# A change to a kernel

A Trainium2 kernel in raw Bass. Each change is traced through the code before it is run; then its result is given, and at the end why.

## The inputs

From the reference program:

~~~python
D_MODEL = 1024
BATCH = 1
SEQ = 1024
DEPTH = 1
CHUNK = 64
Q_BLOCK = 128
MLA_HEADS = 8
QK_NOPE_DIM = 64
QK_ROPE_DIM = 32
QK_HEAD_DIM = QK_NOPE_DIM + QK_ROPE_DIM
V_HEAD_DIM = 64
Q_LORA_RANK = 256
KV_LORA_RANK = 128
ROPE_THETA = 10000.0
CONV_WIDTH = D_MODEL // 2
CONV_KERNEL = 31
N_BRANCHES = 2
N_GROUPS = 4
EXPERTS_PER_GROUP = 8
N_EXPERTS = N_GROUPS * EXPERTS_PER_GROUP
TOP_K_IN_GROUP = 2
EXPERT_FF = 256
EPS = 1e-6
IN_SIZES = (Q_LORA_RANK, KV_LORA_RANK, QK_ROPE_DIM, 2 * CONV_WIDTH, N_BRANCHES * D_MODEL)
IN_COLS = sum(IN_SIZES)
IN_SPLITS = tuple(int(v) for v in np.cumsum(IN_SIZES)[:-1])
kernel_name = "hybrid_mla_conformer_hiermoe_block"
~~~

The reference program's inputs, by name, type and shape:

~~~text
x: float32 [1, 1024, 1024]
positions: int32 [1, 1024]
g_mix: float32 [1, 1024]
w_in: float32 [1, 1024, 3488]
g_q_lora: float32 [1, 256]
w_uq: float32 [1, 256, 768]
g_kv_lora: float32 [1, 128]
w_ukv: float32 [1, 128, 1024]
g_qk_q: float32 [1, 96]
g_qk_k: float32 [1, 96]
w_o_mla: float32 [1, 512, 1024]
w_dw: float32 [1, 31, 512]
b_dw: float32 [1, 512]
g_conv_ln: float32 [1, 512]
b_conv_ln: float32 [1, 512]
w_conv_out: float32 [1, 512, 1024]
b_gates: float32 [1, 2048]
w_out: float32 [1, 1024, 1024]
g_ffn: float32 [1, 1024]
w_group_router: float32 [1, 1024, 4]
b_group_router: float32 [1, 4]
w_expert_router: float32 [1, 1024, 32]
b_expert_router: float32 [1, 32]
w_e_gate: float32 [1, 32, 1024, 256]
w_e_up: float32 [1, 32, 1024, 256]
w_e_down: float32 [1, 32, 256, 1024]
~~~

## The kernel

This version passes the check below. Parts that the changes do not touch are left out, as marked.

~~~python
import concourse.bass as bass
from concourse import mybir
from contextlib import ExitStack
F32 = mybir.dt.float32
F32R = mybir.dt.float32r
BF16 = mybir.dt.bfloat16
I32 = mybir.dt.int32
U32 = mybir.dt.uint32
ALU = mybir.AluOpType
ACT = mybir.ActivationFunctionType
AX = mybir.AxisListType
P = 128
D = 1024
T = 1024
NTILE = T // P
KD = D // P
HEADS, NOPE, ROPE, VD = 8, 64, 32, 64
QK = NOPE + ROPE
HALF = ROPE // 2
QL, KVL = 256, 128
DOWN = QL + KVL + ROPE
CW = 512
NC = CW // P
TAPS = 31
PAD = TAPS - 1
NG, EPG, FF = 4, 8, 256
NE = NG * EPG
EPS = 1e-6
CHUNK = 64
MASKED = -1e30
THETA = 10000.0
OVB = 2 * T // P
MAXB = OVB + NE
SLOTS = 4
DSLOTS = 3
NBT = MAXB + SLOTS
NTAB = 64
GLU_UNITS = 2 * NC
GATE_UNITS = 2 * D // P
IN_UNITS = GLU_UNITS + GATE_UNITS
OUT_UNITS = D // P
TAPS_PER_UNIT = 7
LO_SPLIT = 5
LN_UNIT = 20
def build(nc, x, positions, g_mix, w_in, g_q_lora, w_uq, g_kv_lora, w_ukv, g_qk_q, g_qk_k,
# ... lines 46 to 48 left out
    K = 1024
    base = (nc.sbuf_base + 127) // 128 * 128
    at = {"top": base}
    def place(name, shape, dt, offset):
        return nc.alloc_sbuf_tensor_at(name, shape, dt, offset=offset)
    def room(nbytes):
        o = at["top"]
        at["top"] += (nbytes + 31) // 32 * 32
        assert at["top"] <= nc.sbuf_usable_end, at["top"]
        return o
    def small(name, shape, dt=F32):
        n = 2 if dt == BF16 else 4
        for s in shape[1:]:
            n *= s
        return place(name, shape, dt, room(n))
    R1 = room(64 * K)
    R2 = room(64 * K)
# ... lines 66 to 78 left out
    UW = T + PAD
    up = [place(f"up{c}", [P, UW], F32, o) for c, o in enumerate((R3 + 16 * K, R3 + 20 * K + 256, R2 + 48 * K, R2 + 56 * K))]
    sg = place("sg", [P, T], F32, R3 + 25 * K)
    QTO = room(8 * K)
# ... lines 83 to 110 left out
    wgu_raw = place("wgu_raw", [P, SLOTS, 2, KD, FF], F32, R2)
    wed_raw = place("wed_raw", [P, DSLOTS, 2, D], F32, R3)
    wgu_hi = [place(f"wgu_hi{i}", [P, 2, KD, FF], F32R, R1 + 16 * K * i) for i in range(2)]
    wgu_lo = [place(f"wgu_lo{i}", [P, 2, KD, FF], F32R, o) for i, o in enumerate((R1 + 32 * K, R6 + 8 * K))]
# ... lines 115 to 117 left out
    ONO = room(2 * K)
    On = place("On", [P, HEADS * VD], F32, ONO)
    QDO = room(NTILE * DOWN * 4)
# ... lines 121 to 130 left out
    mrow = small("mrow", [1, 2, P], BF16)
    before = small("before", [P, P], BF16)
    ones_b = small("ones_b", [P, P], BF16)
    one_row = small("one_row", [1, P])
    vecs = place("vecs", [48, P], F32, R6 + 14 * K)
    V_GM, V_BG, V_BD, V_GL, V_BL, V_GQ, V_GK, V_NQ, V_NK = 0, 8, 24, 28, 32, 36, 38, 39, 40
    NV = 41
# ... lines 138 to 157 left out
    rinv = small("rinv", [P, HEADS])
    wr = place("wr", [P, KD, NG + NE], F32, R6)
    br = place("br", [1, NG + NE], F32, R6 + 2 * K)
    lg = place("lg", [P, NTILE, NG], F32, R6 + 3 * K)
    le = place("le", [P, NTILE, NE], F32, R6 + 4 * K)
    pen = place("pen", [P, NG], F32, R6 + 3 * K + 128)
    tg = place("tg", [P, NTILE, NG], F32, R6 + 3 * K + 256)
    te = place("te", [P, NE], F32, R6 + 3 * K + 384)
    ab = small("ab", [P, NTILE + 1, NE], BF16)
# ... lines 167 to 189 left out
    ohbt = place("ohbt", [P, 2 * NTILE, NBT], F32R, R6 + 20 * K)
    down4 = small("down4", [P, NG])
    down32 = small("down32", [P, NE])
    io7 = small("io7", [P, 7])
# ... lines 194 to 212 left out
    h2_d = nc.dram_tensor("h2_rows", (T, D), F32, kind="Internal").ap()
    first_d = nc.dram_tensor("first", (2, P), F32, kind="Internal").ap()
    pb = nc.alloc_psum_tensor("pb", [P, 8, 512], F32)
    def banks(a, n):
        return pb[:, a:a + n, :].rearrange("p b f -> p (b f)")
    ctx = ExitStack()
    with ctx:
        ctx.enter_context(nc.allow_non_contiguous_dma(reason="small per-channel vectors"))
        def sem(name):
            return ctx.enter_context(nc.semaphore(name))
# ... lines 223 to 231 left out
        vec_t, vec_c = sem("vec_t"), sem("vec_c")
        dch, pch = sem("dve_chain"), sem("pool_chain")
        s_ss, s_rs, s_xn, s_xt, s_hp, s_hi, s_lo = [sem(n) for n in
            ("sumsq", "rstd", "x_scaled", "x_transposed", "h_product", "h_hi", "h_lo")]
# ... lines 236 to 248 left out
        mg_hi_ok, mg_lo_ok, wo_hi_ok, wo_lo_ok = [sem(n) for n in ("merged_hi", "merged_lo", "wout_hi_ok", "wout_lo_ok")]
        x1_ps, x1_ok, ss7, rs7, h2_ok, h2t_ps, h2t_ok, lg_ps, lg_ok = [sem(n) for n in
            ("x1_ps", "x1_ok", "ss7", "rs7", "h2_ok", "h2T_ps", "h2T_ok", "logits_ps", "logits_ok")]
        r_in, r_exp, a_ok, rc_ps = [sem(n) for n in ("r_in", "r_exp", "assign", "rank_ps")]
        ohpb_ok, slot_ps, iota_ok = [sem(n) for n in ("slot_factors", "slot_ps", "iota_ok")]
        w_in0 = [sem(f"wgu_in{i}") for i in range(SLOTS)]
        w_in1 = [sem(f"wed_in{i}") for i in range(DSLOTS)]
        gu_here, down_here, btab_ok, btab_ps = sem("wgu_here"), sem("wed_here"), sem("block_table"), sem("block_table_ps")
        dn2_hi, dn2_lo, mt_hi, rc_ok = sem("wed_hi_ok"), sem("wed_lo_ok"), sem("midT_hi_ok"), sem("row_col")
# ... lines 258 to 260 left out
        hgt_ps, hgt_ok, gu_ps, sil_ok, mid_ok, mt_ps, mt_ok, y_ps, y_a = [sem(n) for n in
            ("hgT_ps", "hgT_ok", "gate_up", "silu", "mid", "midT_ps", "midT_ok", "y_ps", "y_sb_a")]
        y_out = [sem("y_out0"), sem("y_out1")]
        y_all = sem("y_all")
        wt_ok = sem("token_weights")
# ... lines 266 to 271 left out
        VALUE_COL, GATE_COL, LOGIT_COL = DOWN, DOWN + CW, DOWN + 2 * CW
        PREP = ["qdT", "q0", "q1", "kv0", "kv1", "qT0", "kT0", "qT1", "kT1"]
        GU_BANK = (2, 6)
        WOUT_ORDER = (4, 5, 6, 0, 1, 2, 7, 3)
        EARLY = ((NTILE - 1) * HEADS + 4, (NTILE - 1) * HEADS + 5)
        def slots(j, h, part):
            got = [("oT", j - 1)] if (h, part) == (2, 1) and j else []
            nxt = {(0, 0): "qdT", (0, 1): "q0", (1, 0): "q1", (1, 1): "kv0", (2, 0): "kv1", (4, 1): "qT0", (5, 1): "kT0", (6, 1): "qT1", (7, 1): "kT1"}
            return got + ([(nxt[h, part], j + 1)] if j + 1 < NTILE and (h, part) in nxt else [])
        order = [(k, 0) for k in PREP]
        for j in range(NTILE):
# ... lines 283 to 286 left out
        SMALL_VECS = ((V_GM, g_mix, 8), (V_BG, b_gates, 16), (V_BD, b_dw, 4), (V_GL, g_conv_ln, 4),
# ... lines 288 to 290 left out
        def _(sp):
            sp.dma_start(xs[:, 0, :], x_v[0]).then_inc(x_in[0], 16)
            sp.dma_start(xs[:, 1, :], x_v[1]).then_inc(x_in[1], 16)
            for row, src, n in SMALL_VECS[4:]:
                sp.dma_start(vecs[row:row + n, :], src[0].rearrange("(a p) -> a p", p=P)).then_inc(small_in, 16)
            sp.dma_start(wdn_raw[:, :, :], win_v[:, :, 0:DOWN]).then_inc(wdn_in, 16)
            for row, src in ((V_NQ, g_qk_q), (V_NK, g_qk_k)):
                for half in range(2):
                    sp.dma_start(vecs[row:row + 1, half * NOPE:(half + 1) * NOPE], src[:, 0:NOPE]).then_inc(small_in, 16)
            sp.dma_start(dwr[:, :], w_dw[0].rearrange("t (c p) -> (t c) p", p=P)).then_inc(small_in, 16)
            sp.dma_start(posi[:, :], positions[0].rearrange("(a p) -> a p", p=P)).then_inc(small_in, 16)
            sp.dma_start(xs[:, 2, :], x_v[2]).then_inc(x_in[2], 16)
            for j in range(3, NTILE):
                sp.dma_start(xs[:, j, :], x_v[j]).then_inc(x_in[j], 16)
            sp.dma_start(gqk[:, 0, :], g_qk_q[0].partition_broadcast(P)).then_inc(late_in, 16)
            sp.dma_start(gqk[:, 1, :], g_qk_k[0].partition_broadcast(P)).then_inc(late_in, 16)
            sp.wait_ge(dn_hi, 1)
            sp.wait_ge(dn_lo, 2)
            def load_unit(b, col):
                sp.dma_start(ws_raw[:, b, :, :], win_v[:, :, bass.ds(col, P)]).then_inc(ws_in[b], 16)
            load_unit(0, GATE_COL)
            load_unit(1, VALUE_COL)
            with sp.Fori(1, NC) as i:
                for b, col in enumerate((GATE_COL, VALUE_COL)):
                    sp.wait_ge(u_hi, i * 2 + (b - 1))
                    sp.wait_ge(u_lo, i * 2 + (b - 1))
                    load_unit(b, i * P + col)
            with sp.Fori(0, GATE_UNITS // 2) as i:
                for b in range(2):
                    sp.wait_ge(u_hi, i * 2 + (GLU_UNITS + b - 1))
                    sp.wait_ge(u_lo, i * 2 + (GLU_UNITS + b - 1))
                    load_unit(b, i * (2 * P) + (LOGIT_COL + b * P))
            sp.wait_ge(u_hi, IN_UNITS)
            sp.wait_ge(u_lo, IN_UNITS)
            sp.dma_start(wuq[:, :, :], w_uq[0].rearrange("(k p) c -> p k c", p=P)).then_inc(uq_in, 16)
            sp.wait_ge(u_mm, IN_UNITS - 1)
            sp.dma_start(wukv[:, :], w_ukv[0]).then_inc(ukv_in, 16)
            sp.wait_ge(m_full, at_stage["kT1", NTILE - 1] + 1)
            for c in range(OUT_UNITS):
                u = IN_UNITS + c
                if c >= 2:
                    sp.wait_ge(u_hi, u - 1)
                    sp.wait_ge(u_lo, u - 1)
                sp.dma_start(ws_raw[:, u % 2, 0:4, :], wo_v[:, :, c * P:(c + 1) * P]).then_inc(ws_in[u % 2], 16)
                sp.dma_start(ws_raw[:, u % 2, 4:8, :], wco_v[:, :, c * P:(c + 1) * P]).then_inc(ws_in[u % 2], 16)
                if c == 1:
                    sp.wait_ge(sp_hi, 4)
                    sp.wait_ge(sp_lo, 4)
                    sp.dma_start(wout[:, :, :], w_out[0].rearrange("(k p) c -> p k c", p=P)).then_inc(wout_in, 16)
            sp.wait_ge(u_mm, IN_UNITS + OUT_UNITS)
            sp.dma_start(wr[:, :, 0:NG], w_group_router[0].rearrange("(k p) c -> p k c", p=P)).then_inc(gff_in, 16)
            sp.dma_start(wr[:, :, NG:NG + NE], w_expert_router[0].rearrange("(k p) c -> p k c", p=P)).then_inc(gff_in, 16)
            sp.dma_start(br[:, 0:NG], b_group_router).then_inc(gff_in, 16)
            sp.dma_start(br[:, NG:NG + NE], b_expert_router).then_inc(gff_in, 16)
            sp.dma_start(gffb[:, :], g_ffn[0].partition_broadcast(P)).then_inc(gff_in, 16)
            pair = "(o p i) f -> p o (i f)"
            def load_gu(e):
                b = e % SLOTS
                sp.dma_start(wgu_raw[:, b, 0, :, :].rearrange("p (o i) f -> p o (i f)", i=2), w_e_gate[0, e].rearrange(pair, p=P, i=2)).then_inc(w_in0[b], 16)
                sp.dma_start(wgu_raw[:, b, 1, :, :].rearrange("p (o i) f -> p o (i f)", i=2), w_e_up[0, e].rearrange(pair, p=P, i=2)).then_inc(w_in0[b], 16)
            def load_down(e):
                b = e % DSLOTS
                sp.dma_start(wed_raw[:, b, :, :], w_e_down[0, e].rearrange("(k p) f -> p k f", p=P)).then_inc(w_in1[b], 16)
            def confirm_gu(e):
                sp.wait_ge(w_in0[e % SLOTS], 32 * (e // SLOTS + 1))
                sp.sem_inc(gu_here, 1)
            def confirm_down(e):
                sp.wait_ge(w_in1[e % DSLOTS], 16 * (e // DSLOTS + 1))
                sp.sem_inc(down_here, 1)
            for j in range(NTILE + 1):
                if j < NTILE:
                    if j >= 2:
                        sp.wait_ge(x1_ok, j - 1)
                    sp.dma_start(xb[:, j % 2, :], x_v[j]).then_inc(xb_in[j % 2], 16)
                else:
                    sp.wait_ge(x1_ps, NTILE)
                    load_gu(0)
                if j >= 1:
                    sp.wait_ge(h2_ok, j)
                    sp.dma_start(h2_d[(j - 1) * P:j * P, :], h2[:, (j - 1) % 2, :]).then_inc(h2_out[(j - 1) % 2], 16)
                    sp.dma_start(out_v[j - 1], x1[:, j - 1, :]).then_inc(x1_out, 16)
            for e in range(1, SLOTS):
                load_gu(e)
                load_down(e - 1)
            confirm_gu(0)
            sp.wait_ge(bexp_ok, 1)
            confirm_gu(1)
            for e in range(SLOTS, NE + 2):
                confirm_gu(e - 2)
                confirm_down(e - SLOTS)
                if e < NE:
                    split = sp.value_load(landed_by[0:1, e - SLOTS:e - SLOTS + 1], min_val=2, max_val=2 * MAXB)
                    sp.wait_ge(gu_lo, split)
                    load_gu(e)
                if e >= SLOTS + 1:
                    split = sp.value_load(landed_by[0:1, e - SLOTS - 1:e - SLOTS], min_val=2, max_val=2 * MAXB)
                    sp.wait_ge(dn2_lo, split)
                    load_down(e - 2)
            for e in range(NE - 2, NE):
                confirm_down(e)
            sp.wait_ge(y_all, 2)
        @block.gpsimd
        def _(pool):
            g = nc.gpsimd
            n = [0]
            def link(ins):
                n[0] += 1
                ins.then_inc(pch, 1)
                pool.wait_ge(pch, n[0])
            link(g.memset(ident[:, :], 0.0))
            g.affine_select(out=ident[:, :], in_=ident[:, :], compare_op=ALU.not_equal, fill=1.0, base=0,
                            pattern=[[-1, P]], channel_multiplier=1).then_inc(ident_ok, 1)
            g.memset(mean_w[:, :], 1.0 / CW)
            g.memset(eps[:, :], EPS)
            g.memset(mhalf[:, :, :], -0.5)
            for f in range(HALF):
# ... lines 407 to 411 left out
            g.memset(zero_i[:, :], 0)
            link(g.memset(before[:, :], 0.0))
            g.affine_select(out=before[:, :], in_=before[:, :], compare_op=ALU.is_ge, fill=1.0, base=0,
                            pattern=[[-1, P]], channel_multiplier=1)
            link(g.memset(mrow[:, :, :], 0.0))
# ... lines 417 to 419 left out
            g.iota(home[:, :], pattern=[[P, NE]], base=0, channel_multiplier=0, allow_small_or_imprecise_dtypes=True)
            g.iota(down4[:, :], pattern=[[-1, NG]], base=NG, channel_multiplier=0, allow_small_or_imprecise_dtypes=True)
            g.iota(down32[:, :], pattern=[[-1, NE]], base=NE, channel_multiplier=0, allow_small_or_imprecise_dtypes=True)
            g.iota(io7[:, :], pattern=[[P, 7]], base=P, channel_multiplier=0, allow_small_or_imprecise_dtypes=True)
            g.iota(up32[:, :], pattern=[[1, NE]], base=1, channel_multiplier=0, allow_small_or_imprecise_dtypes=True)
            g.iota(pcol[:, :], pattern=[[1, 1]], base=0, channel_multiplier=1, allow_small_or_imprecise_dtypes=True)
            g.iota(io4[:, :], pattern=[[SLOTS, MAXB // SLOTS]], base=0, channel_multiplier=0, allow_small_or_imprecise_dtypes=True).then_inc(consts, 1)
            def rstd(dst, src, count, power):
                link(g.tensor_scalar(dst, src, 1.0 / count, EPS, ALU.mult, ALU.add))
                return g.tensor_tensor(dst, dst, power, ALU.pow)
            for j in range(NTILE):
                pool.wait_ge(s_ss, j + 1)
                rstd(rs1[:, j:j + 1], ss1[:, j:j + 1], D, mhalf[:, 0, 0:1]).then_inc(s_rs, 1)
                if j == 2:
                    pool.wait_ge(dn_hi, 1)
                    g.tensor_tensor(wdn[1][:, LO_SPLIT:KD, :], wdn_raw[:, LO_SPLIT:KD, :], wdn[0][:, LO_SPLIT:KD, :].bitcast(F32), ALU.subtract).then_inc(dn_lo, 1)
            pool.wait_ge(ss3_ok, NTILE)
            for c, width in enumerate((QL, KVL)):
                rstd(ss3[:, c, :], ss3[:, c, :], width, mhalf[:, 0, :]).then_inc(down_rs, 1)
            for t in range(NTILE):
                pool.wait_ge(head_ss, 2 * t + 1)
                link(rstd(ssh[:, 0, :], ssh[:, 0, :], QK, mhalf[:, 0, :]))
                link(g.tensor_tensor(qn[:, :, :], qn[:, :, :], ssh[:, 0, :].unsqueeze(2).broadcast_to([P, HEADS, QK]), ALU.mult))
                rot = qn[:, :, NOPE:QK]
                if t == 0:
                    pool.wait_ge(tab_ok, 1)
                g.tensor_tensor(tmpr[:, :, 0:HALF], rot[:, :, HALF:ROPE], rtab[:, 1, t:t + 1, 0:HALF].broadcast_to([P, HEADS, HALF]), ALU.mult)
                link(g.tensor_tensor(tmpr[:, :, HALF:ROPE], rot[:, :, 0:HALF], rtab[:, 1, t:t + 1, HALF:ROPE].broadcast_to([P, HEADS, HALF]), ALU.mult))
                link(g.tensor_tensor(rot, rot, rtab[:, 0, t:t + 1, :].broadcast_to([P, HEADS, ROPE]), ALU.mult))
                g.tensor_tensor(rot, rot, tmpr[:, :, :], ALU.add).then_inc(qk_ok, 1)
                pool.wait_ge(head_ss, 2 * t + 2)
                link(rstd(ssh[:, 1, :], ssh[:, 1, :], QK, mhalf[:, 0, :]))
                k = kn if t else kn_first
                g.tensor_tensor(k[:, :, 0:NOPE], k[:, :, 0:NOPE], ssh[:, 1, :].unsqueeze(2).broadcast_to([P, HEADS, NOPE]), ALU.mult)
                g.tensor_tensor(k[:, :, NOPE:QK], krr[:, t:t + 1, :].broadcast_to([P, HEADS, ROPE]),
                                ssh[:, 1, :].unsqueeze(2).broadcast_to([P, HEADS, ROPE]), ALU.mult).then_inc(qk_ok, 1)
            for j in range(NTILE):
                pool.wait_ge(ss7, j + 1)
                rstd(rs1[:, j:j + 1], ss1[:, j:j + 1], D, mhalf[:, 0, 0:1]).then_inc(rs7, 1)
            g.iota(iop[:, :], pattern=[[1, P]], base=0, channel_multiplier=0, allow_small_or_imprecise_dtypes=True)
            g.iota(iob[:, :], pattern=[[1, NBT]], base=0, channel_multiplier=0, allow_small_or_imprecise_dtypes=True).then_inc(iota_ok, 1)
            pool.wait_ge(a_ok, NTILE)
            for b in range(2):
                g.memset(hg[b][:, :], 0.0).then_inc(hg_zero, 1)
            for b in range(2):
                pool.dma_start(first_d[b:b + 1, :].rearrange("a p -> p a"), ident[:, 0:1]).then_inc(y_out[b], 16)
            for i in range(2):
                pool.wait_ge(h2_out[i], 16 * NTILE // 2)
            def gather(b, count, made):
                if made is not None:
                    pool.wait_ge(hgt_ps, made)
                    g.tensor_tensor(icol[b][:, :], stok[:, bass.ds(count - 1, 1)], zero_i[:, :], ALU.add).then_inc(ic_ok, 1)
                pool.wait_ge(ic_ok, count)
                pool.sem_inc(pch, 1)
                g.indirect_dma_start(out=hg[b][:, :], out_offset=None, in_=h2_d,
                                     in_offset=bass.IndirectOffsetOnAxis(ap=icol[b][:, 0:1].bitcast(U32), axis=0),
                                     bounds_check=T - 1, oob_is_err=False).then_inc(hg_in[b], 16)
            def scatter(b, count, before):
                g.tensor_tensor(rcol[b][:, :], stok[:, bass.ds(count - 1, 1)], zero_i[:, :], ALU.add).then_inc(rc_ok, 1)
                pool.wait_ge(rc_ok, count)
                pool.wait_ge(y_a, count + 1)
                pool.sem_inc(pch, 1)
                pool.wait_ge(y_out[1 - b], before)
                pool.sem_inc(pch, 1)
                g.indirect_dma_start(out=out[0], out_offset=bass.IndirectOffsetOnAxis(ap=rcol[b][:, 0:1].bitcast(U32), axis=0),
                                     in_=yb[b][:, :], in_offset=None, compute_op=ALU.add,
                                     bounds_check=T - 1, oob_is_err=False).then_inc(y_out[b], 16)
            pool.wait_ge(hg_zero, 2)
            for k in range(SLOTS):
                gather(k % 2, k + 1, k - 1 if k >= 2 else None)
            pool.wait_ge(x1_out, 16 * NTILE)
            pool.wait_ge(bexp_ok, 1)
            last = pool.value_load(ntrip_i[0:1, 0:1], min_val=NE // SLOTS - 1, max_val=MAXB // SLOTS - 1)
            with pool.Fori(0, last) as i:
                for q in range(SLOTS):
                    gather(q % 2, i * SLOTS + (q + SLOTS + 1), i * SLOTS + (q + SLOTS - 1))
                    scatter(q % 2, i * SLOTS + (q + 1), i * (8 * SLOTS) + 16 * ((q + 1) // 2 + 1))
            for q in range(SLOTS):
                scatter(q % 2, last * SLOTS + (q + 1), last * (8 * SLOTS) + 16 * ((q + 1) // 2 + 1))
            for b in range(2):
                pool.wait_ge(y_out[b], last * (8 * SLOTS) + (8 * SLOTS + 16))
                pool.sem_inc(y_all, 1)
        @block.scalar
        def _(act):
            a = nc.scalar
            for row, src, n in SMALL_VECS[:4]:
                act.dma_start(vecs[row:row + n, :], src[0].rearrange("(a p) -> a p", p=P)).then_inc(small_in, 16)
            def sumsq(j):
                act.wait_ge(x_in[j], 16)
                if j:
                    act.wait_ge(s_ss, j)
                a.activation(sqj[:, :], xs[:, j, :], ACT.Square, accum_out=ss1[:, j:j + 1]).then_inc(s_ss, 1)
            def down_out(j):
                act.wait_ge(dn_ps, j + 1)
                a.activation(qd[:, j, :], pb[:, 6 + j % 2, 0:DOWN], ACT.Copy).then_inc(dn_ev, 1)
                act.wait_ge(dn_ev, j + 1)
                if j:
                    act.wait_ge(ss3_ok, j)
                for s, (lo, hi) in enumerate(((0, QL), (QL, QL + KVL), (QL + KVL, DOWN))):
                    i = a.activation(sq3[:, lo:hi], qd[:, j, lo:hi], ACT.Square, accum_out=ss3[:, s, j:j + 1])
                i.then_inc(ss3_ok, 1)
            sumsq(0)
            sumsq(1)
            sumsq(2)
            for j in range(NTILE):
                act.wait_ge(s_hp, j + 1)
                a.activation(hT[0][:, :, j * P:(j + 1) * P], hp[:, j % 2, :, :], ACT.Copy).then_inc(s_hi, 1)
                if j == 0:
                    act.wait_ge(wdn_in, 16)
                    a.activation(wdn[0][:, :, :], wdn_raw[:, :, :], ACT.Copy).then_inc(dn_hi, 1)
                if j + 3 < NTILE:
                    sumsq(j + 3)
                if j:
                    down_out(j - 1)
            def unit_hi(u):
                act.wait_ge(ws_in[u % 2], 16 * (u // 2 + 1) if u < IN_UNITS else 16 * (IN_UNITS // 2) + 32 * ((u - IN_UNITS) // 2 + 1))
                if u >= 2:
                    act.wait_ge(u_mm, u - 1)
                a.activation(ws[0][:, u % 2, :, :], ws_raw[:, u % 2, :, :], ACT.Copy).then_inc(u_hi, 1)
            def misc(kind, t):
                s = at_stage[kind, t]
                M = pb[:, 7, :]
                if kind in ("q0", "q1"):
                    act.wait_ge(m_full, s + 1)
                    h = 4 * (kind == "q1")
                    a.activation(qn[:, h:h + 4, :], M[:, 0:4 * QK].rearrange("p (h c) -> p h c", h=4), ACT.Copy).then_inc(m_free, 1)
                    if kind == "q1":
                        act.wait_ge(m_free, s + 1)
                        if t:
                            act.wait_ge(head_ss, 2 * t)
                        a.activation((sq2 if t else sq2_first)[:, :, :], qn[:, :, :], ACT.Square).then_inc(qk_sq, 1)
                if kind in ("kv0", "kv1"):
                    act.wait_ge(m_full, s + 1)
# ... lines 553 to 605 left out
            def exps(n):
                j, h = divmod(n, HEADS)
                w = (j + 1) * P
                act.wait_ge(mx_ok, n + 1)
                if n >= 2:
                    act.wait_ge(pt_ok, n - 1)
                a.activation(pr[:, n % 2, 0:w], banks(2 * (n % 2), 2)[:, 0:w], ACT.Exp,
                             bias=nmax[:, n % 2:n % 2 + 1], accum_out=rsum[:, j % 2, h:h + 1]).then_inc(ex_ok, 1)
# ... lines 614 to 641 left out
            def wout_half(k):
                if k in (0, 2):
                    act.wait_ge(u_mm, IN_UNITS + OUT_UNITS - 1 + k // 2)
                a.activation(wout_hi[k][:, :], wout[:, k, :], ACT.Copy).then_inc(wo_hi_ok, 1)
# ... lines 646 to 659 left out
            def half_two(j):
                act.wait_ge(h2t_ps, j + 1)
                if j >= 2:
                    act.wait_ge(lg_ps, j - 1)
                a.activation(h2T[:, j % 2, :, :], banks(4, 2).rearrange("p (k t) -> p k t", k=KD), ACT.Copy).then_inc(h2t_ok, 1)
# ... lines 665 to 675 left out
            def table(col):
                return btab_i[0:1, bass.ds(col, 1)]
            def expert_of(n, i):
                return act.value_load(table(i * SLOTS + n), min_val=1, max_val=NE)
            def expert_hi(q, h, e):
                ks = slice(h * (KD // 2), (h + 1) * (KD // 2))
                raw = wgu_raw[:, 0, :, ks, :] if e is None else wgu_raw[:, bass.ds((e + (SLOTS - 1)) % SLOTS, 1), :, ks, :].rearrange("p o g k f -> p (o g) k f")
                if e is not None and h == 0:
                    act.wait_ge(gu_here, e)
                a.activation(wgu_hi[q % 2][:, :, ks, :], raw, ACT.Copy).then_inc(gu_hi, 1)
            def down_hi(q, i, e):
                act.wait_ge(down_here, e)
                act.wait_ge(y_ps, i * SLOTS + (q + 1))
                for h in range(2):
                    a.activation(wed_hi[:, h, :], wed_raw[:, bass.ds((e + (DSLOTS - 1)) % DSLOTS, 1), h, :].rearrange("p o f -> p (o f)"), ACT.Copy).then_inc(dn2_hi, 1)
            def silu(q, i):
                nth = i * SLOTS + (q + 1)
                act.wait_ge(gu_ps, nth)
                a.activation(sil[:, :], pb[:, GU_BANK[q % 2], 0:FF], ACT.Silu).then_inc(sil_ok, 1)
            def gathered_hi(q, count):
                act.wait_ge(hgt_ps, count)
                a.activation(hgT[q % 2][0][:, :, :], banks(0, 2).rearrange("p (k t) -> p k t", k=KD), ACT.Copy).then_inc(hgt_hi, 1)
            act.wait_ge(x1_out, 16 * NTILE)
# ... lines 699 to 707 left out
            gathered_hi(1, 2)
            last = act.value_load(ntrip_i[0:1, 0:1], min_val=NE // SLOTS - 1, max_val=MAXB // SLOTS - 1)
            act.wait_ge(swt_ps, 1)
            def act_block(q, i, left, e):
# ... lines 712 to 724 left out
                act.wait_ge(y_ps, nth + 1)
                act.wait_ge(y_out[q % 2], i * (8 * SLOTS) + 16 * (q // 2 + 1))
                a.activation(yb[q % 2][:, :], banks(4, 2), ACT.Copy, scale=swt[:, bass.ds(i * SLOTS + q, 1)]).then_inc(y_a, 1)
            silu(0, 0)
# ... lines 729 to 731 left out
            down_hi(0, 0, expert_of(0, 0))
            with act.Fori(0, last) as i:
                e = {n: expert_of(n, i) for n in (1, 2)}
                for q in range(SLOTS):
                    act_block(q, i, SLOTS, e)
            e = {n: expert_of(n, last) for n in (1, 2)}
            for q in range(SLOTS):
                act_block(q, last, SLOTS - q, e)
        @block.vector
        def _(dve):
            v = nc.vector
            n = [0]
            def link(ins):
                n[0] += 1
                ins.then_inc(dch, 1)
                dve.wait_ge(dch, n[0])
            def row_scale(j):
                dve.wait_ge(s_rs, j + 1)
                v.tensor_scalar(xs[:, j, :], xs[:, j, :], rs1[:, j:j + 1], None, ALU.mult).then_inc(s_xn, 1)
# ... lines 751 to 762 left out
            def lo_half(j):
                dve.wait_ge(s_hi, j + 1)
                v.tensor_tensor(hT[1][:, :, j * P:(j + 1) * P], hp[:, j % 2, :, :],
                                hT[0][:, :, j * P:(j + 1) * P].bitcast(F32), ALU.subtract).then_inc(s_lo, 1)
# ... lines 767 to 779 left out
            def unit_lo(u):
                dve.wait_ge(u_hi, u + 1)
                if u >= 2:
                    dve.wait_ge(u_mm, u - 1)
                v.tensor_tensor(ws[1][:, u % 2, :, :], ws_raw[:, u % 2, :, :], ws[0][:, u % 2, :, :].bitcast(F32), ALU.subtract).then_inc(u_lo, 1)
            def tap(k):
                c, t = divmod(k, TAPS)
                w = dwc[:, t * NC + c:t * NC + c + 1]
                src = up[c][:, t:t + T]
                if t == 0:
                    link(v.tensor_scalar(cv[:, c, :], src, w, vcol[:, V_BD + c:V_BD + c + 1], ALU.mult, ALU.add))
                else:
                    i = v.scalar_tensor_tensor(out=cv[:, c, :], in0=src, scalar=w, in1=cv[:, c, :], op0=ALU.mult, op1=ALU.add)
                    if t < TAPS - 1:
                        link(i)
                    else:
                        i.then_inc(conv_done, 1)
            def rotary_angles():
# ... lines 798 to 801 left out
                TWO_PI = 6.283185307179586
# ... lines 803 to 810 left out
                PI = 3.1415925
# ... lines 812 to 816 left out
            def rotary_tables():
                dve.wait_ge(sin_ok, 1)
                sin, cos = sincos[:, 0, :, :], sincos[:, 1, :, :]
                def gain(w, half):
                    return gqk[:, w, NOPE + half * HALF:NOPE + (half + 1) * HALF].unsqueeze(1).broadcast_to([P, NTILE, HALF])
                v.tensor_tensor(rtab[:, 0, :, 0:HALF], cos, gain(0, 0), ALU.mult)
                v.tensor_tensor(rtab[:, 0, :, HALF:ROPE], cos, gain(0, 1), ALU.mult)
# ... lines 824 to 832 left out
            def misc(kind, t):
                s = at_stage[kind, t]
                M = pb[:, 7, :]
# ... lines 836 to 891 left out
            def rowmax(n):
                j, h = divmod(n, HEADS)
                dve.wait_ge(sc_ok, n + 1)
                if n >= 2:
                    dve.wait_ge(ex_ok, n - 1)
                v.tensor_reduce(out=nmax[:, n % 2:n % 2 + 1], in_=banks(2 * (n % 2), 2)[:, 0:(j + 1) * P],
                                axis=AX.X, op=ALU.max, negate=True).then_inc(mx_ok, 1)
            def conv_lo(c):
                dve.wait_ge(sp_hi, c + 1)
                v.tensor_tensor(aT[1][:, 4 + 2 * c:6 + 2 * c, :], cv[:, 2 * c:2 * c + 2, :], aT[0][:, 4 + 2 * c:6 + 2 * c, :].bitcast(F32), ALU.subtract).then_inc(sp_lo, 1)
# ... lines 902 to 904 left out
            rowmax(1)
            for m in range(NTILE * HEADS):
                j, h = divmod(m, HEADS)
                dve.wait_ge(pt_ok, m + 1)
                if m >= 2:
                    dve.wait_ge(pv_ok, m - 1)
                v.tensor_copy(pT[:, m % 2, 0:min(512, (j + 1) * P)], banks(4, 1)[:, 0:min(512, (j + 1) * P)]).then_inc(pt_d, 1)
                for k, t in slots(j, h, 0):
                    misc(k, t)
                if m + 2 < NTILE * HEADS:
                    rowmax(m + 2)
                for k, t in slots(j, h, 1):
                    misc(k, t)
                if m in EARLY:
                    unit_lo(IN_UNITS + EARLY.index(m))
                if m + 1 == NTILE * HEADS:
                    conv_lo(0)
                if h + 1 == HEADS:
                    dve.wait_ge(ex_ok, m + 1)
                    link(v.reciprocal(rinv[:, :], rsum[:, j % 2, :]))
                    dve.wait_ge(pv_ok, m + 1)
                    if j:
                        dve.wait_ge(m_free, at_stage["oT", j - 1] + 1)
                    v.tensor_tensor(On[:, :].rearrange("p (h c) -> p h c", h=HEADS), pb[:, 6, :].rearrange("p (h c) -> p h c", h=HEADS),
                                    rinv[:, :].unsqueeze(2).broadcast_to([P, HEADS, VD]), ALU.mult).then_inc(on_ok, 1)
            conv_lo(1)
            for c in range(2):
                dve.wait_ge(sp_hi, c + 3)
                v.tensor_tensor(aT[1][:, 2 * c:2 * c + 2, :], attnT[:, 2 * c:2 * c + 2, :], aT[0][:, 2 * c:2 * c + 2, :].bitcast(F32), ALU.subtract).then_inc(sp_lo, 1)
            def wout_rest(k, count):
                dve.wait_ge(wo_hi_ok, count)
                v.tensor_tensor(wout_lo[:, k, :], wout[:, k, :], wout_hi[k][:, :].bitcast(F32), ALU.subtract).then_inc(wo_lo_ok, 1)
            def merged_lo(c):
                dve.wait_ge(mg_hi_ok, c + 1)
                v.tensor_tensor(mg[1][:, c, :], gates[:, c, :], mg[0][:, c, :].bitcast(F32), ALU.subtract).then_inc(mg_lo_ok, 1)
            for c in range(OUT_UNITS):
                dve.wait_ge(u_mm, IN_UNITS + c + 1)
                v.tensor_tensor(gates[:, c, :], gates[:, c, :], banks(4 * (c % 2), 2), ALU.mult)
                v.tensor_tensor(gates[:, KD + c, :], gates[:, KD + c, :], banks(4 * (c % 2) + 2, 2), ALU.mult).then_inc(yab_used, 1)
                dve.wait_ge(yab_used, c + 1)
                v.tensor_tensor(gates[:, c, :], gates[:, c, :], gates[:, KD + c, :], ALU.add).then_inc(mg_ok, 1)
                if c + 2 < OUT_UNITS:
                    unit_lo(IN_UNITS + c + 2)
                if 2 <= c < 6:
                    wout_rest(c + 2, c - 1)
                merged_lo(c)
                if c == 6:
                    wout_rest(0, 5)
                    wout_rest(1, 6)
            wout_rest(2, 7)
            wout_rest(3, 8)
            def logits_out(j):
                dve.wait_ge(lg_ps, j + 1)
                v.tensor_copy(lg[:, j, :], pb[:, 6, 0:NG])
                v.tensor_copy(le[:, j, :], pb[:, 6, NG:NG + NE]).then_inc(lg_ok, 1)
            def route(j):
                dve.wait_ge(lg_ok, j + 1)
                col, L = slice(j, j + 1), le[:, j, :]
                link(v.reduce_max(first[:, col], lg[:, j, :], axis=AX.X))
                link(v.tensor_scalar(tg[:, j, :], lg[:, j, :], first[:, col], None, ALU.subtract))
                link(v.scalar_tensor_tensor(out=pen[:, :], in0=tg[:, j, :], scalar=0.0, in1=down4[:, :], op0=ALU.is_ge, op1=ALU.mult))
                link(v.reduce_max(logit[0][:, col], pen[:, :], axis=AX.X))
                link(v.tensor_scalar(pen[:, :], pen[:, :], logit[0][:, col], -1.0, ALU.is_equal, ALU.add))
                grp = L.rearrange("p (g e) -> p g e", g=NG)
                link(v.scalar_tensor_tensor(out=grp, in0=pen[:, :].unsqueeze(2).broadcast_to([P, NG, EPG]), scalar=-MASKED, in1=grp, op0=ALU.mult, op1=ALU.add))
                for c in range(2):
                    top = logit[c][:, col]
                    link(v.reduce_max(top, L, axis=AX.X))
                    link(v.scalar_tensor_tensor(out=te[:, :], in0=L, scalar=top, in1=down32[:, :], op0=ALU.is_ge, op1=ALU.mult))
                    link(v.reduce_max(first[:, col], te[:, :], axis=AX.X))
                    link(v.tensor_scalar(oh[c][:, j, :], te[:, :], first[:, col], None, ALU.is_equal))
                    if c == 0:
                        link(v.scalar_tensor_tensor(out=L, in0=oh[0][:, j, :], scalar=2 * MASKED, in1=L, op0=ALU.mult, op1=ALU.add))
                v.tensor_tensor(ab[:, j, :], oh[0][:, j, :], oh[1][:, j, :], ALU.add).then_inc(a_ok, 1)
            dve.wait_ge(gff_in, 16 * 5)
            for j in range(NTILE):
                dve.wait_ge(x1_ps, j + 1)
                dve.wait_ge(xb_in[j % 2], 16 * (j // 2 + 1))
                v.tensor_tensor(x1[:, j, :], xb[:, j % 2, :], banks(2 * (j % 2), 2), ALU.add).then_inc(x1_ok, 1)
                dve.wait_ge(ss7, j + 1)
                dve.wait_ge(rs7, j + 1)
                if j >= 2:
                    dve.wait_ge(h2_out[j % 2], 16 * (j // 2))
                    dve.wait_ge(h2t_ps, j - 1)
                v.scalar_tensor_tensor(out=h2[:, j % 2, :], in0=x1[:, j, :], scalar=rs1[:, j:j + 1], in1=gffb[:, :], op0=ALU.mult, op1=ALU.mult).then_inc(h2_ok, 1)
                if j >= 2:
                    logits_out(j - 2)
                    route(j - 2)
            for j in (NTILE - 2, NTILE - 1):
                logits_out(j)
                route(j)
            dve.wait_ge(a_ok, NTILE)
            v.tensor_tensor(second[:, :], logit[1][:, :], logit[0][:, :], ALU.subtract).then_inc(r_in, 1)
            def row(t, n):
                return t.unsqueeze(1).broadcast_to([P, NTILE, n])
            dve.wait_ge(rc_ps, 1)
            total = pb[:, 0, NE * NTILE:NE * (NTILE + 1)]
            ranks = pb[:, 0, 0:NE * NTILE].rearrange("p (j e) -> p j e", j=NTILE)
            link(v.tensor_tensor(cmp7[:, :, :], total.unsqueeze(2).broadcast_to([P, NE, 7]), io7[:, :].unsqueeze(1).broadcast_to([P, NE, 7]), ALU.is_gt))
            link(v.reduce_sum(nb[:, :], cmp7[:, :, :], axis=AX.X))
            link(v.tensor_tensor_scan(incl[:, :], one32[:, :], nb[:, :], 0.0, ALU.mult, ALU.add))
            link(v.tensor_tensor(shift[:, :], incl[:, :], nb[:, :], ALU.subtract))
            link(v.scalar_tensor_tensor(out=shift[:, :], in0=shift[:, :], scalar=float(P), in1=home[:, :], op0=ALU.mult, op1=ALU.add))
            link(v.tensor_tensor(rank[:, :, :], ranks, row(shift[:, :], NE), ALU.add))
            for c in range(2):
                link(v.tensor_tensor(oh[c][:, :, :], oh[c][:, :, :], rank[:, :, :], ALU.mult))
            for c in range(2):
                i = v.reduce_sum(pos2[:, c, :], oh[c][:, :, :], axis=AX.X)
            link(i)
            link(v.tensor_copy(pidx[:, :, :], pos2[:, :, :]))
            v.tensor_single_scalar(phi_i[:, :, :], pidx[:, :, :], 7, op=ALU.logical_shift_right)
            link(v.tensor_single_scalar(plo_i[:, :, :], pidx[:, :, :], P - 1, op=ALU.bitwise_and))
            v.tensor_copy(phi[:, :, :], phi_i[:, :, :])
            link(v.tensor_copy(plo[:, :, :], plo_i[:, :, :]))
            dve.wait_ge(iota_ok, 1)
            def flat(t):
                return t.rearrange("p c j -> p (c j)").unsqueeze(2)
            def count(t, n):
                return t.unsqueeze(1).broadcast_to([P, 2 * NTILE, n])
            v.tensor_tensor(ohp[:, :, :], flat(plo[:, :, :]).broadcast_to([P, 2 * NTILE, P]), count(iop[:, :], P), ALU.is_equal)
            link(v.tensor_tensor(ohb[:, :, :], flat(phi[:, :, :]).broadcast_to([P, 2 * NTILE, NBT]), count(iob[:, :], NBT), ALU.is_equal))
            for c in range(2):
                i = v.tensor_tensor(ohbt[:, c * NTILE:(c + 1) * NTILE, :], ohb[:, c * NTILE:(c + 1) * NTILE, :], trow[:, :].unsqueeze(2).broadcast_to([P, NTILE, NBT]), ALU.mult)
# ... lines 1028 to 1050 left out
            def expert_of(n, i):
                return dve.value_load(btab_i[0:1, bass.ds(i * SLOTS + n, 1)], min_val=1, max_val=NE)
            def expert_lo(q, h, i, e):
                ks = slice(h * (KD // 2), (h + 1) * (KD // 2))
                dve.wait_ge(gu_hi, i * (2 * SLOTS) + (2 * q + h + 1))
                v.tensor_tensor(wgu_lo[q % 2][:, :, ks, :], wgu_raw[:, bass.ds((e + (SLOTS - 1)) % SLOTS, 1), :, ks, :].rearrange("p o g k f -> p (o g) k f"), wgu_hi[q % 2][:, :, ks, :].bitcast(F32), ALU.subtract).then_inc(gu_lo, 1)
            def gathered_lo(b, count):
                dve.wait_ge(hgt_hi, count)
                v.tensor_tensor(hgT[b][1][:, :, :], banks(0, 2).rearrange("p (k t) -> p k t", k=KD), hgT[b][0][:, :, :].bitcast(F32), ALU.subtract).then_inc(hgt_ok, 1)
            for i in range(2):
                dve.wait_ge(h2_out[i], 16 * NTILE // 2)
            dve.wait_ge(bexp_ok, 1)
            last = dve.value_load(ntrip_i[0:1, 0:1], min_val=NE // SLOTS - 1, max_val=MAXB // SLOTS - 1)
            e0 = expert_of(0, 0)
            expert_lo(0, 0, 0, e0)
# ... lines 1066 to 1073 left out
            def middle(q, i):
                nth = i * SLOTS + (q + 1)
                dve.wait_ge(sil_ok, nth)
                v.tensor_tensor(mid[:, :], sil[:, :], pb[:, GU_BANK[q % 2], FF:2 * FF], ALU.mult).then_inc(mid_ok, 1)
            def down_lo(q, i, e):
                for h in range(2):
                    dve.wait_ge(dn2_hi, i * (2 * SLOTS) + (2 * q + h + 1))
                    v.tensor_tensor(wed_lo[:, h, :], wed_raw[:, bass.ds((e + (DSLOTS - 1)) % DSLOTS, 1), h, :].rearrange("p o f -> p (o f)"), wed_hi[:, h, :].bitcast(F32), ALU.subtract).then_inc(dn2_lo, 1)
            def dve_block(q, i, left, e):
                b, nth = q % 2, i * SLOTS + (q + 1)
# ... lines 1084 to 1098 left out
            down_lo(0, 0, e0)
            with dve.Fori(0, last) as i:
                e = {n: expert_of(n, i) for n in (1, 2)}
                for q in range(SLOTS):
                    dve_block(q, i, SLOTS, e)
            e = {n: expert_of(n, last) for n in (1, 2)}
            for q in range(SLOTS):
                dve_block(q, last, SLOTS - q, e)
        @block.tensor
        def _(pe):
            t_ = nc.tensor
            def three(out, w, m, start, stop):
                t_.matmul(out, w(0), m(0), start=start, stop=False)
                t_.matmul(out, w(0), m(1), start=False, stop=False)
                return t_.matmul(out, w(1), m(0), start=False, stop=stop)
            def scaled_T(j):
                pe.wait_ge(s_xn, j + 1)
                if j == 0:
                    pe.wait_ge(ident_ok, 1)
                if j >= 2:
                    pe.wait_ge(s_hp, j - 1)
                for k in range(KD):
                    i = t_.transpose(banks(2 * (j % 2), 2)[:, k * P:(k + 1) * P], xs[:, j, k * P:(k + 1) * P], ident[:, :])
                i.then_inc(s_xt, 1)
# ... lines 1123 to 1141 left out
            def misc(kind, t):
                s = at_stage[kind, t]
                M = pb[:, 7, :]
# ... lines 1145 to 1170 left out
            def unit(b, between=None):
                for f in range(2):
                    for k in range(KD):
                        if between and (f, k) in between:
                            misc(between[f, k], 0)
                        i = three(pb[:, 2 * b + 2 + f, :], lambda s: ws[s][:, b, k, :], lambda s: hT[s][:, k, f * 512:(f + 1) * 512], k == 0, k == KD - 1)
                i.then_inc(u_mm, 1)
# ... lines 1178 to 1205 left out
            def scores(n):
                j, h = divmod(n, HEADS)
                w = (j + 1) * P
                if h % 4 == 0:
                    pe.wait_ge(m_free, at_stage[f"kT{h // 4}", j] + 1)
                if n >= 2:
                    pe.wait_ge(ex_ok, n - 1)
                S = banks(2 * (n % 2), 2)
                for f in range(0, w, 512):
                    e = min(w, f + 512)
                    t_.matmul(S[:, f:e], qT[0:QK, j % 2, h * P:(h + 1) * P], kT[0:QK, h, f:e], start=True, stop=(e < w))
                t_.matmul(S[:, w - P:w], mrow[0:1, 0, :], mrow[0:1, 1, :], start=False, stop=True).then_inc(sc_ok, 1)
            def probs_T(n):
                j, h = divmod(n, HEADS)
                pe.wait_ge(ex_ok, n + 1)
                if n >= 1:
                    pe.wait_ge(pt_d, n)
                    if (n - 1) // HEADS >= 4:
                        pe.wait_ge(pt_a, n - 4 * HEADS)
                for k in range(j + 1):
                    i = t_.transpose(banks(4, 2)[:, k * P:(k + 1) * P], pr[:, n % 2, k * P:(k + 1) * P], ident[:, :])
                i.then_inc(pt_ok, 1)
            def pv(n):
                j, h = divmod(n, HEADS)
                pe.wait_ge(pt_d, n + 1)
                if j >= 4:
                    pe.wait_ge(pt_a, n + 1 - 4 * HEADS)
                if h == 0 and j:
                    pe.wait_ge(on_ok, j)
                for k in range(j + 1):
                    i = t_.matmul(pb[:, 6, h * VD:(h + 1) * VD], pT[:, n % 2, k * P:(k + 1) * P], vv[:, k, h * VD:(h + 1) * VD], start=(k == 0), stop=(k == j))
                i.then_inc(pv_ok, 1)
# ... lines 1238 to 1255 left out
            def branches(b, first=False):
                for br_ in (1, 0):
                    for f in range(2):
                        for k in range(4):
                            if first and f == 0 and k % 2 == 0:
                                pe.wait_ge(sp_lo, 1 + k // 2 + 2 * (1 - br_))
                            i = three(pb[:, 4 * b + 2 * br_ + f, :], lambda s: ws[s][:, b, 4 * br_ + k, :],
                                      lambda s: aT[s][:, 4 * br_ + k, f * 512:(f + 1) * 512], k == 0, k == 3)
                i.then_inc(u_mm, 1)
# ... lines 1265 to 1275 left out
            def h2_T(j):
                pe.wait_ge(h2_ok, j + 1)
                if j >= 1:
                    pe.wait_ge(h2t_ok, j)
                for k in range(KD):
                    i = t_.transpose(banks(4, 2)[:, k * P:(k + 1) * P], h2[:, j % 2, k * P:(k + 1) * P], ident[:, :])
                i.then_inc(h2t_ps, 1)
            def logits(j):
                pe.wait_ge(h2t_ok, j + 1)
                if j >= 1:
                    pe.wait_ge(lg_ok, j)
                for k in range(KD):
                    t_.matmul(pb[:, 6, 0:NG + NE], h2T[:, j % 2, k, :], wr[:, k, :], start=(k == 0), stop=False)
                t_.matmul(pb[:, 6, 0:NG + NE], one_row[0:1, :], br[0:1, :], start=False, stop=True).then_inc(lg_ps, 1)
            def keep_busy(count, bank=7):
                for _ in range(count):
                    t_.matmul(pb[:, bank, 0:P], ident[:, :], ident[:, :], start=True, stop=True)
            for j in range(NTILE):
# ... lines 1294 to 1316 left out
            N = NE * (NTILE + 1)
            t_.matmul(pb[:, 0, 0:N], before[:, :], ab[:, :, :].rearrange("p j e -> p (j e)"), start=True, stop=False)
            for j in range(NTILE):
                i = t_.matmul(pb[:, 0, NE * (j + 1):N].rearrange("p (j e) -> p j e", e=NE), ones_b[:, :],
# ... lines 1321 to 1333 left out
            i.then_inc(swt_ps, 1)
            pe.sem_inc(y_a, 1)
            pe.sem_inc(y_ps, 1)
            def gather_T(b, gathers, evacuated):
                pe.wait_ge(hg_in[b], gathers)
                if evacuated is not None:
                    pe.wait_ge(hgt_ok, evacuated)
                cols = hg[b][:, :].rearrange("t (o p i) -> t o i p", p=P, i=2)
                for k in range(KD):
                    i = t_.transpose(banks(0, 2)[:, k * P:(k + 1) * P], cols[:, k // 2, k % 2, :], ident[:, :])
                i.then_inc(hgt_ps, 1)
            def gate_up(q, i, h):
                nth = i * SLOTS + (q + 1)
                if h == 0:
                    pe.wait_ge(hgt_ok, nth)
                pe.wait_ge(gu_lo, i * (2 * SLOTS) + (2 * q + 1 + h))
                for k in range(h * (KD // 2), (h + 1) * (KD // 2)):
                    m = three(pb[:, GU_BANK[q % 2], :], lambda s: hgT[q % 2][s][:, k, :], lambda s: (wgu_lo if s else wgu_hi)[q % 2][:, :, k, :], k == 0, k == KD - 1)
                if h == 1:
                    m.then_inc(gu_ps, 1)
            def mid_T(q, i):
                pe.wait_ge(mid_ok, i * SLOTS + (q + 1))
                for f in range(2):
                    m = t_.transpose(pb[:, 3, f * P:(f + 1) * P], mid[:, f * P:(f + 1) * P], ident[:, :])
                m.then_inc(mt_ps, 1)
            def down(q, i):
                nth = i * SLOTS + (q + 1)
                pe.wait_ge(mt_ok, nth)
                pe.wait_ge(dn2_lo, i * (2 * SLOTS) + (2 * q + 2))
                pe.wait_ge(y_a, nth)
                for h in range(2):
                    for f in range(2):
                        m = three(pb[:, 4 + h, :], lambda s: midT[s][:, f, :], lambda s: (wed_lo if s else wed_hi)[:, f, h * 512:(h + 1) * 512], f == 0, f == 1)
                m.then_inc(y_ps, 1)
            def pe_block(q, i, nxt, more):
                if nxt:
                    gate_up((q + 1) % SLOTS, i + (q + 1) // SLOTS, 0)
                mid_T(q, i)
                if more:
                    gather_T(q % 2, i * (8 * SLOTS) + 16 * (q // 2 + 2), i * SLOTS + (q + 2))
                if nxt:
                    gate_up((q + 1) % SLOTS, i + (q + 1) // SLOTS, 1)
                down(q, i)
# ... lines 1377 to 1381 left out
            pe.wait_ge(bexp_ok, 1)
            last = pe.value_load(ntrip_i[0:1, 0:1], min_val=NE // SLOTS - 1, max_val=MAXB // SLOTS - 1)
            with pe.Fori(0, last) as i:
                for q in range(SLOTS):
                    pe_block(q, i, True, True)
            for q in range(SLOTS):
                pe_block(q, last, q + 1 < SLOTS, q < SLOTS - 2)
_INS = ["x", "positions", "g_mix", "w_in", "g_q_lora", "w_uq", "g_kv_lora", "w_ukv", "g_qk_q", "g_qk_k",
        "w_o_mla", "w_dw", "b_dw", "g_conv_ln", "b_conv_ln", "w_conv_out", "b_gates", "w_out", "g_ffn",
        "w_group_router", "b_group_router", "w_expert_router", "b_expert_router",
        "w_e_gate", "w_e_up", "w_e_down"]
_OUTS = [((1, T, D), "float32")]
def kernel(**inputs):
# ... lines 1395 to 1399 left out
    for name in _INS:
        a = np.ascontiguousarray(inputs[name])
        arrays[f"in_{name}"] = a
        args.append(nc.dram_tensor(f"in_{name}", a.shape, mybir.dt.from_np(a.dtype), kind="ExternalInput").ap())
    for i, (shape, dtype) in enumerate(_OUTS):
        args.append(nc.dram_tensor(f"out_{i}", shape, mybir.dt.from_np(np.dtype(dtype)), kind="ExternalOutput").ap())
    build(nc, *args)
    r = run_bass_kernel_spmd(nc, [arrays], core_ids=[0])
    return r.results[0]["out_0"]
~~~

## The check

Each version is built for the chip and then run in the instruction-level simulator with its race detector on. The run must end, and the outputs must be finite and agree with the reference within bounds. A version can fail by a data race, a semaphore race, a deadlock, NaN or inf, wrong values, a read of memory that it has not written, or a refusal by the build. The simulator fills memory that was never written with NaN and refuses most reads of bytes that still belong to an earlier tile.

## Change 1, to the kernel above

~~~diff
--- before.py
+++ after.py
@@ -344,12 +344,14 @@
             sp.dma_start(br[:, NG:NG + NE], b_expert_router).then_inc(gff_in, 16)
             sp.dma_start(gffb[:, :], g_ffn[0].partition_broadcast(P)).then_inc(gff_in, 16)
             pair = "(o p i) f -> p o (i f)"
-            def load_gu(e):
-                b = e % SLOTS
+            def expert_at(n):
+                return n % NG * EPG + n // NG
+            def load_gu(n):
+                b, e = n % SLOTS, expert_at(n)
                 sp.dma_start(wgu_raw[:, b, 0, :, :].rearrange("p (o i) f -> p o (i f)", i=2), w_e_gate[0, e].rearrange(pair, p=P, i=2)).then_inc(w_in0[b], 16)
                 sp.dma_start(wgu_raw[:, b, 1, :, :].rearrange("p (o i) f -> p o (i f)", i=2), w_e_up[0, e].rearrange(pair, p=P, i=2)).then_inc(w_in0[b], 16)
-            def load_down(e):
-                b = e % DSLOTS
+            def load_down(n):
+                b, e = n % DSLOTS, expert_at(n)
                 sp.dma_start(wed_raw[:, b, :, :], w_e_down[0, e].rearrange("(k p) f -> p k f", p=P)).then_inc(w_in1[b], 16)
             def confirm_gu(e):
                 sp.wait_ge(w_in0[e % SLOTS], 32 * (e // SLOTS + 1))
@@ -474,12 +476,10 @@
                 g.indirect_dma_start(out=hg[b][:, :], out_offset=None, in_=h2_d,
                                      in_offset=bass.IndirectOffsetOnAxis(ap=icol[b][:, 0:1].bitcast(U32), axis=0),
                                      bounds_check=T - 1, oob_is_err=False).then_inc(hg_in[b], 16)
-            def scatter(b, count, before):
+            def scatter(b, count):
                 g.tensor_tensor(rcol[b][:, :], stok[:, bass.ds(count - 1, 1)], zero_i[:, :], ALU.add).then_inc(rc_ok, 1)
                 pool.wait_ge(rc_ok, count)
                 pool.wait_ge(y_a, count + 1)
-                pool.sem_inc(pch, 1)
-                pool.wait_ge(y_out[1 - b], before)
                 pool.sem_inc(pch, 1)
                 g.indirect_dma_start(out=out[0], out_offset=bass.IndirectOffsetOnAxis(ap=rcol[b][:, 0:1].bitcast(U32), axis=0),
                                      in_=yb[b][:, :], in_offset=None, compute_op=ALU.add,
@@ -493,9 +493,9 @@
             with pool.Fori(0, last) as i:
                 for q in range(SLOTS):
                     gather(q % 2, i * SLOTS + (q + SLOTS + 1), i * SLOTS + (q + SLOTS - 1))
-                    scatter(q % 2, i * SLOTS + (q + 1), i * (8 * SLOTS) + 16 * ((q + 1) // 2 + 1))
+                    scatter(q % 2, i * SLOTS + (q + 1))
             for q in range(SLOTS):
-                scatter(q % 2, last * SLOTS + (q + 1), last * (8 * SLOTS) + 16 * ((q + 1) // 2 + 1))
+                scatter(q % 2, last * SLOTS + (q + 1))
             for b in range(2):
                 pool.wait_ge(y_out[b], last * (8 * SLOTS) + (8 * SLOTS + 16))
                 pool.sem_inc(y_all, 1)
@@ -956,7 +956,7 @@
             def logits_out(j):
                 dve.wait_ge(lg_ps, j + 1)
                 v.tensor_copy(lg[:, j, :], pb[:, 6, 0:NG])
-                v.tensor_copy(le[:, j, :], pb[:, 6, NG:NG + NE]).then_inc(lg_ok, 1)
+                v.tensor_copy(le[:, j, :].rearrange("p (e g) -> p g e", g=NG), pb[:, 6, NG:NG + NE].rearrange("p (g e) -> p g e", g=NG)).then_inc(lg_ok, 1)
             def route(j):
                 dve.wait_ge(lg_ok, j + 1)
                 col, L = slice(j, j + 1), le[:, j, :]
@@ -965,7 +965,7 @@
                 link(v.scalar_tensor_tensor(out=pen[:, :], in0=tg[:, j, :], scalar=0.0, in1=down4[:, :], op0=ALU.is_ge, op1=ALU.mult))
                 link(v.reduce_max(logit[0][:, col], pen[:, :], axis=AX.X))
                 link(v.tensor_scalar(pen[:, :], pen[:, :], logit[0][:, col], -1.0, ALU.is_equal, ALU.add))
-                grp = L.rearrange("p (g e) -> p g e", g=NG)
+                grp = L.rearrange("p (e g) -> p g e", g=NG)
                 link(v.scalar_tensor_tensor(out=grp, in0=pen[:, :].unsqueeze(2).broadcast_to([P, NG, EPG]), scalar=-MASKED, in1=grp, op0=ALU.mult, op1=ALU.add))
                 for c in range(2):
                     top = logit[c][:, col]
~~~

### Trace

1. Hunks in order.
   - Hunk 1: `expert_at(n)` is added. `load_gu` and `load_down` keep ring slots `n % SLOTS` and `n % DSLOTS`, but fetch DRAM expert `n % NG * EPG + n // NG`. It touches wgu_raw, wed_raw, w_in0 and w_in1.
   - Hunk 2: `scatter` loses `before`, one `pool.sem_inc(pch, 1)` and `pool.wait_ge(y_out[1 - b], before)`. It touches rcol, yb, out and y_out.
   - Hunk 3: both scatter calls lose the third argument.
   - Hunk 4: `logits_out` writes le in (e g) column order from PSUM bank 6, which stays in (g e) order.
   - Hunk 5: `grp` in `route` views L as "p (e g) -> p g e".

2. Do weights and logits agree on the new numbering? PSUM column 4+g*8+e goes to le column e*4+g. For n=0, 1, 4, 31, `expert_at` gives 0, 8, 1, 31. Column n=1 is e=0, g=1, which is expert 8. Column 4 is e=1, g=0, which is expert 1. Column 31 is e=7, g=3, which is expert 31. The map is a bijection, and both sides use it. The wr and br columns feeding bank 6 are unpermuted, and hunk 4 performs the permutation once.

3. Do the mask and the tie rule survive? `pen` is [P, NG], broadcast over e to [P, NG, EPG], and `grp` has that shape with steps 1 and 4, so group g's penalty reaches exactly its eight columns. `down32` favours the smallest n. Inside one group that is the smallest e, as before. Then oh, ab, rank and `home` all work by column n. Both tensors of the new copy are fp32, the output is in SBUF, and the strides stay within the partition. VectorE may read PSUM at element-aligned addresses. This is legal and closed.

4. Do the load rings still match? `confirm_gu(e)` waits `w_in0[e % SLOTS]` for `32 * (e // SLOTS + 1)`, with e being the position. `load_gu(4)` fills slot 0, and its confirmation needs 64: two loads of 32 each. Consumers use `(e + (SLOTS - 1)) % SLOTS` with a one-based position. Position 1 gives slot 0. The semaphores and slots are unchanged; only the DRAM source index moves, and it stays within 0..31.

5. How many scatters may now be in flight? Let block m be zero-based. `scatter` issues after `pool.wait_ge(y_a, count + 1)`, with count=m+1. The PE gives y_a one initial increment, so this is the evacuation of block m. Before it, `act_block` waits `y_out[q % 2]` for `i * (8 * SLOTS) + 16 * (q // 2 + 1)`. At m=0 that is 16, the dummy DMA. At m=2 it is 32, which is scatter 0. At i=1, q=0 it is 48, which is scatter 2. So scatter m starts only after scatter m-2 has landed, while m-1 can be open beside m. yb[b] is safe.

6. Can blocks m-1 and m name the same output row? `home` has P per column and `shift` adds P times the exclusive prefix of nb, so each expert's blocks are contiguous. Two blocks of one expert hold different tokens. Neighbouring positions n and n+1 have different n % NG, hence different groups. A token takes both experts from one group, whose positions lie at least 4 apart with at least one block each. Real rows therefore differ, by data only. The padding entries of stok are made in omitted lines, and nothing is asserted about them.

7. Is that disjointness an order? No. Both DMAs have `out=out[0]` with `compute_op=ALU.add`, on y_out[0] and y_out[1]. The Trainium skill's DMA page says that an accumulate reads its destination and writes it later, and that the same queue does not order two DMAs. Only row disjointness keeps these apart. An overlap test that takes the named region `out[0]` finds a conflict, while one that resolves rows does not. This one is possible, not certain.

8. What else did the removed wait protect? `scatter` begins with `g.tensor_tensor(rcol[b][:, :], ...)`, and the earlier DMA of the same b uses `ap=rcol[b][:, 0:1]` as its offsets. Does anything finish scatter m-2 before the rcol write of block m? Previously scatter m-1 waited on `y_out[1 - b]`, which is the semaphore of scatter m-2. For m=2 by the old formula, scatter 1 had q=1 and waited for y_out[0] >= 32, so scatter 0 was complete before rcol[0] was rewritten.

9. Now m=2, i=0, q=2. The pool has issued scatter 0 (offsets rcol[0]), gather count 6 and scatter 1. Scatter 1 waited y_a >= 3, whose evacuation waited y_out[1] >= 16, the dummy only. Gather count 7 waits `hgt_ps` >= 5. That transpose is block 4's, issued in `pe_block` 2 after `down` 1, which waits y_a >= 2, the evacuation of block 0. No link there reaches y_out[0] >= 32. The pool then writes rcol[0]. The wait that would prove scatter 0 done is inside y_a >= 4, and it stands after this write.

10. A middle trip, m=6 (i=1, q=2): scatter 5's wait y_a >= 7 rests on y_out[1] >= 48, which is scatter 3. Gather count 11 waits hgt_ps >= 9, issued after `down` 5 with y_a >= 6. That covers evacuation of block 4, which needed y_out[0] >= 48, scatter 2. Scatter 4 would be y_out[0] >= 64, unproved. In the tail, gathers are gone and `scatter(q % 2, last * SLOTS + (q + 1))` has even fewer waits.

11. Does rc_ok close it? `.then_inc(rc_ok, 1)` followed by `pool.wait_ge(rc_ok, count)` orders the new write before the new DMA. It says nothing of the old DMA's read. The gather side differs: its icol write follows `pool.wait_ge(hgt_ps, made)`, and that transpose needed hg_in of the same buffer. The GpSimd cores compute the descriptors, so the offsets may be read early on silicon, but the Trainium skill does not say that the offset read is finished before the completion semaphore. By semaphores alone, the rcol read and its rewrite are unordered.

12. Are counts or semaphores broken? Each y_out[b] gains 16 from the dummy and 32 per trip. The final wait `last * 32 + 48` equals 16+32*(last+1). Same-semaphore scatters stay separated by step 5. The removed pch increment is followed by no later `link` on the pool. There is no deadlock, since only waits went away.

13. Weighing. The renumbering holds, and no row sum looks wrong. The removed wait left two accesses without order: the rcol[b] rewrite against scatter m-2's offset read, first at m=2, and the neighbouring accumulates into `out[0]`, first at m=1. A pass would need the detector to resolve the actual rows and to count offsets as read at issue. The forecast is a data race, with values otherwise expected to be right.

Verdict before the run: it fails with a data race (chance of passing: 36 in 100).

### Result

The version failed with a data race.

~~~text
RaceCondition: Single-core race (core 0)
WRITE(rcol0_214) without proper synchronization with prior op READ(rcol0_214) that updates y_out0 to 32, but this WRITE only waited on y_out0 >= 16.
Prior Instruction I-1544 :  PL DMACopy out=[dt.float32@out_0_set:[[1024, 1024], [1, 1024]]] in=[dt.float32@yb0_117_set:[[1024, 128], [1, 1024]], dt.uint32@rcol0_214_set:[[1, 128], [1, 1]], R[Pool_val_1023_1542]] queue=qPoolDynamic mode=Copy oob_is_err=False cce_op=AluOpType.add single_packet=False ant_dge_precooked=False  update:S[y_out0]+=16
Current Instruction I-1582 :  PL TensorTensor out=[dt.int32@rcol0_214_set:[[1, 128], [1, 1]]] in=[dt.int32@stok_209_set:R[Pool_tmp_1585][[52, 128], [1, 1]], dt.int32@zero_i_210_set:[[1, 128], [1, 1]]] op=AluOpType.add  update:S[row_col]++1
~~~

## Trying a fix

Steps 8 and 9 found this fault: the `rcol0` write, I-1582, had waited only for `y_out0 >= 16`, while I-1544, scatter 0, ends its offset read at 32. The repair must put that wait before the write, on `y_out[b]`, leaving the neighbouring scatter free to overlap.

~~~diff
--- before.py
+++ after.py
@@ -477,5 +477,6 @@
                                      in_offset=bass.IndirectOffsetOnAxis(ap=icol[b][:, 0:1].bitcast(U32), axis=0),
                                      bounds_check=T - 1, oob_is_err=False).then_inc(hg_in[b], 16)
-            def scatter(b, count):
+            def scatter(b, count, before):
+                pool.wait_ge(y_out[b], before)
                 g.tensor_tensor(rcol[b][:, :], stok[:, bass.ds(count - 1, 1)], zero_i[:, :], ALU.add).then_inc(rc_ok, 1)
                 pool.wait_ge(rc_ok, count)
@@ -494,7 +495,7 @@
                 for q in range(SLOTS):
                     gather(q % 2, i * SLOTS + (q + SLOTS + 1), i * SLOTS + (q + SLOTS - 1))
-                    scatter(q % 2, i * SLOTS + (q + 1))
+                    scatter(q % 2, i * SLOTS + (q + 1), i * (8 * SLOTS) + 16 * (q // 2 + 1))
             for q in range(SLOTS):
-                scatter(q % 2, last * SLOTS + (q + 1))
+                scatter(q % 2, last * SLOTS + (q + 1), last * (8 * SLOTS) + 16 * (q // 2 + 1))
             for b in range(2):
                 pool.wait_ge(y_out[b], last * (8 * SLOTS) + (8 * SLOTS + 16))
~~~

Block 2 now waits for 32 and block 4 for 48, exactly the completion of scatter m-2, before `rcol[b]` is rewritten. That scatter is already issued, so no deadlock arises, and no later increment of the same semaphore is in flight. The remaining risk is the overlapping accumulates into `out[0]`: the first report did not name them although scatter 1 was issued before I-1582. Real rows differ, but padding entries rest on omitted lines. Chance of passing: 80 in 100.

The patched version passed the check.

The run confirms the cure: `scatter` now proves block m-2's DMA complete before rewriting `rcol[b]`, and a neighbouring scatter can still be open. Given up is an early rewrite of `rcol[b]`. Moving `pool.wait_ge(y_a, count + 1)` above that write should serve too, since its evacuation waits for the same count (not run). That real and padding rows never meet in `out[0]` is not proven; the patched version was not run on a chip.

## Why change 1 failed

The rule comes from the message: a compute write over a DMA operand must be ordered after the DMA's completion; a wait for the value that the completion gives, or a chain of waits that contains one, does that. Before the change, block m-1's scatter waited for block m-2's on the same queue, ahead of the rewrite.

Harm on a chip is unclear. Q7 cores compute the descriptors. If the offsets were still unread, rows would be added to wrong tokens (not run).

The trace in hindsight. The forecast of a data race was right. Steps 8 to 10 decided it, and they hold; step 9 lands on the reported pair. The result settles that the detector does not count the offsets as read at issue. Step 13 named a second possible fault, neighbouring accumulates into `out[0]`. The patched version still leaves them unordered, since its wait is on the same b, and it passed, so the checker does not object to them; whether it resolves their rows is not shown. Step 6 argues that real rows differ. The padding rows rest on omitted `stok` lines, and the chip's behaviour there stays open (not run). Step 9 also could not see all of `act_block` and `dve_block`; the message confirms that nothing there closes the gap.

To carry over. When a wait between two indirect DMAs is removed because their destination rows differ, check what else it ordered. The rewrite of the offset buffer must be ordered after the earlier DMA's completion; a wait placed before the write serves, either on that DMA's semaphore or on an event that itself waited for it.
